# A change to a kernel

A Trainium2 kernel in raw Bass. Each change is traced through the code before it is run; then its result is given, and at the end why.

## The inputs

From the reference program:

~~~python
D_MODEL = 1024
BATCH = 1
SEQ = 256
DEPTH = 2
GRID_W = 64
CTX_LEN = 256
N_MOD = 6
EPS = 1e-6
N_EVEN = (DEPTH + 1) // 2
N_ODD = DEPTH // 2
MLA_HEADS = 8
MLA_NOPE = 64
MLA_ROPE = 32
MLA_V = 64
MLA_Q_RANK = 256
MLA_KV_RANK = 128
MLA_SCALE = (MLA_NOPE + MLA_ROPE) ** -0.5
CONV_CH = 512
CONV_WIDTH = 31
AB_IN = MLA_Q_RANK + MLA_KV_RANK + MLA_ROPE + 2 * CONV_CH
AB_MIX = MLA_HEADS * MLA_V + CONV_CH
ROPE_BASE = 10000.0
Q_BLOCK = 128
HG_HEADS = 8
HG_DK = 128
HG_DV = D_MODEL // HG_HEADS
HG_F = HG_HEADS * HG_DK
HG_V = HG_HEADS * HG_DV
HG_IN = 3 * HG_F + 2 * HG_V
HG_CHUNK = 64
PEER_HEADS = 8
PEER_NKEYS = 128
PEER_EXPERTS = PEER_NKEYS * PEER_NKEYS
PEER_QDIM = 256
PEER_HALF = PEER_QDIM // 2
PEER_TOPK = 16
PEER_BLOCK = 128
kernel_name = 'hybrid_mla_conformer_hgrn2_peer_block'
_drawn_inputs = setup_inputs
def setup_inputs(seed: int = 0) -> dict:
    key = jax.random.key(seed)
    ks = iter(jax.random.split(key, 32))
    def nrm(shape, scale):
        return jax.random.normal(next(ks), shape, jnp.float32) * scale
    def gain(shape):
        return 1.0 + nrm(shape, 0.02)
    d = D_MODEL
    return {
        'x': nrm((BATCH, SEQ, d), 1.0),
        'c': nrm((BATCH, d), 1.0),
        'ctx': nrm((BATCH, CTX_LEN, d), 1.0),
        'c_ctx': nrm((d,), 1.0),
        'ada_w': nrm((DEPTH, d, N_MOD * d), 0.5 * d ** -0.5),
        'ada_b': nrm((DEPTH, N_MOD * d), 0.02),
        'norm1_g': gain((DEPTH, d)),
        'norm2_g': gain((DEPTH, d)),
        'ab_w_in': nrm((N_EVEN, d, AB_IN), d ** -0.5),
        'mla_q_norm_g': gain((N_EVEN, MLA_Q_RANK)),
        'mla_w_uq': nrm((N_EVEN, MLA_Q_RANK, MLA_HEADS * (MLA_NOPE + MLA_ROPE)), MLA_Q_RANK ** -0.5),
        'mla_kv_norm_g': gain((N_EVEN, MLA_KV_RANK)),
        'mla_w_ukv': nrm((N_EVEN, MLA_KV_RANK, MLA_HEADS * (MLA_NOPE + MLA_V)), MLA_KV_RANK ** -0.5),
        'conv_w': nrm((N_EVEN, CONV_WIDTH, CONV_CH), CONV_WIDTH ** -0.5),
        'conv_b': nrm((N_EVEN, CONV_CH), 0.02),
        'conv_ln_g': gain((N_EVEN, CONV_CH)),
        'conv_ln_b': nrm((N_EVEN, CONV_CH), 0.02),
        'ab_w_out': nrm((N_EVEN, AB_MIX, d), AB_MIX ** -0.5),
        'hg_w_in': nrm((N_ODD, d, HG_IN), d ** -0.5),
        'hg_lower_bound': nrm((DEPTH, 2, HG_F), 0.1),
        'hg_norm_g': gain((N_ODD, HG_V)),
        'hg_w_out': nrm((N_ODD, HG_V, d), HG_V ** -0.5),
        'peer_w_q': nrm((DEPTH, d, PEER_HEADS * PEER_QDIM), d ** -0.5),
        'peer_sub_keys': nrm((DEPTH, PEER_HEADS, 2, PEER_NKEYS, PEER_HALF), PEER_HALF ** -0.5),
        'peer_u': nrm((DEPTH, PEER_EXPERTS, d), d ** -0.5),
        'peer_v': nrm((DEPTH, PEER_EXPERTS, d), 0.25),
        'final_norm_g': gain((d,)),
    }
def setup_inputs(seed=0):
    import zlib
    import numpy as np
    out = dict(_drawn_inputs(seed))
    spreads = {}
    factors = {'ctx': 3.041,
     'norm1_g': 5.707,
     'norm2_g': 6.083,
     'mla_q_norm_g': 8.0,
     'mla_kv_norm_g': 8.0,
     'conv_b': 8.0,
     'conv_ln_g': 8.0,
     'conv_ln_b': 8.0,
     'hg_lower_bound': 3.781,
     'hg_norm_g': 8.0,
     'final_norm_g': 2.8}
    for name, (base, spread) in spreads.items():
        noise = np.random.default_rng([zlib.crc32(name.encode()), seed]).standard_normal(out[name].shape)
        drawn = base * np.exp(spread * noise) if base else spread * noise
        out[name] = __import__('jax').numpy.asarray(drawn.astype(out[name].dtype))
    for name, factor in factors.items():
        out[name] = (out[name] * factor).astype(out[name].dtype)
    return out
~~~

## The kernel

This version passes the check below. Parts that the changes do not touch are left out, as marked.

~~~python
import concourse.bass as bass
from concourse import mybir
from contextlib import ExitStack, contextmanager
FP32 = mybir.dt.float32
U32 = mybir.dt.uint32
ALU = mybir.AluOpType
ACT = mybir.ActivationFunctionType
AX = mybir.AxisListType.X
P = 128
D = 1024
KT = D // P
T = 256
# ... lines 13 to 16 left out
NOPE, ROPE, VDIM = 64, 32, 64
# ... lines 18 to 22 left out
CHUNK = 64
TOPK = 16
RING = 4
NEG = -3.0e38
C_ID, C_MASK, C_IOTA, C_COS, C_SIN, C_END = 0, 128, 384, 400, 656, 912
SLOTS = 8
DIAGS = 8
class Chain:
    def __init__(self, eng, sem, base=0):
        self.eng, self.sem, self.base, self.n = eng, sem, base, 0
    def __call__(self, ins):
        self.n += 1
        ins.then_inc(self.sem, 1)
        self.eng.wait_ge(self.sem, self.base + self.n)
def build(nc, t, out):
    with ExitStack() as whole:
        def sem(name):
            return whole.enter_context(nc.semaphore(name))
# ... lines 41 to 49 left out
        def sb(name, shape, dt=FP32, ctx=whole, align=32):
            return ctx.enter_context(nc.sbuf_tensor(name, shape, dt, align_bytes=align))
        def ps(name, shape, ctx):
            return ctx.enter_context(nc.psum_tensor(name, shape, FP32))
        xT = sb("xT", [P, KT, N2])
        cst = sb("cst", [P, C_END])
        ones = sb("ones", [P, P])
        vecs = sb("vecs", [P, 128])
        modT = sb("modT", [P, 2, 6, KT, 2])
        gainT = sb("gainT", [P, 2, 2, KT, 2])
        wring = sb("wring", [P, RING, KT * P])
        ident = cst[:, C_ID:C_ID + P]
        V_N1, V_N2, V_FIN, V_QG, V_KVG, V_CB, V_LNG, V_LNB, V_HGN = 0, 16, 32, 40, 42, 43, 47, 51, 55
        w_loaded = [sem(f"w_loaded{j}") for j in range(RING)]
# ... lines 64 to 67 left out
        first = [sum(n for _, n in lin[:i]) for i in range(len(lin))]
        def load_tile(sp, name, i, g):
            if g >= RING:
                sp.wait_ge(acc_ready, g - (RING - 1))
            sp.dma_start(wring[:, g % RING, :], t[name][i]).then_inc(w_loaded[g % RING], 16)
# ... lines 73 to 81 left out
        def lin_matmuls(pe, which, psum, rhs, n_cols, after=None):
            name, n = lin[which]
            g0 = first[which]
            for i in range(n):
                j = i % RING
                pe.wait_ge(w_loaded[j], 16 * ((g0 + i) // RING + 1))
# ... lines 88 to 100 left out
        def lin_done(eng, which, tiles=None):
            name, n = lin[which]
            eng.wait_ge(acc_free, RING + first[which] + (tiles or n))
# ... lines 104 to 118 stand in the diff
        uv_loaded = [sem(f"uv_loaded{j}") for j in range(SLOTS)]
        def peer_layer(l, sem, hT, beside, output):
            passes = ([(3, T), (4, 0)], [(8, 0)])[l]
            peer_phase(nc, t, sem, sb, ps, xT, modT, cst, ident, l, load_tile, lin_ahead,
                       [(which, first[which], c0) for which, c0 in passes], w_loaded, wring, acc_ready, acc_free, uv_loaded,
# ... lines 124 to 137 left out
        with ExitStack() as c:
            arena = sb("arena", [P, A_END], ctx=c)
            states = arena[:, 0:2 * HEADS * P].rearrange("p (d h n) -> p d h n", d=2, h=HEADS)
            with phase_semaphores() as front_sem:
                front_phase(nc, t, front_sem, sb, ps, xT, modT, gainT, cst, vecs, ones, ident, arena, hT, by_feature, scT, adab,
# ... lines 143 to 169 left out
        def last_companions(sem, turned, xT_done, H2, pY, rest, s_pick, picks, c1):
            gate, gain = hT[:, 0:4, 0:T], hT[:, 4:8, 0:T]
# ... lines 172 to 175 left out
            finish = RowFinish(nc, sem, 1, picks, xT, modT, gainT, vecs, ident, {"gate": gate, "gain": gain}, row,
# ... lines 177 to 179 left out
        def output(sem, sides, pY, pqs, pt, uv, diag, small, H2, qT, S, keys, s_keys, s_sc, s_sce):
# ... lines 181 to 184 left out
            return RowOutput(nc, t, sem, xT, modT, gainT, vecs, ones, ident, hT[:, :, 0:T], by_feature, xT[:, :, T:N2], V_HGN,
# ... lines 186 to 188 left out
def front_phase(nc, t, sem, sb, ps, xT, modT, gainT, cst, vecs, ones, ident, arena, hT, mixc, scT, adab, convw, mod_finish,
                first, w_loaded, wring, acc_ready, acc_free, load_tile, lin_ahead, cols):
    V_N1, V_QG, V_KVG, V_CB, V_LNG, V_LNB = cols
    CX = slice(T, N2)
    XX = slice(0, T)
# ... lines 194 to 200 stand in the diff
    with ExitStack() as c:
        h1 = sb("h1", [P, KT, N2], ctx=c)
        Qc = sb("Qc", [P, HEADS, T], ctx=c)
# ... lines 204 to 212 stand in the diff
        prob = sb("prob", [P, 2, T], ctx=c)
        probT = sb("probT", [P, 2, T], ctx=c)
        O = sb("O", [P, 2, HEADS * VDIM], ctx=c)
# ... lines 216 to 218 left out
        lat_sq = O[:].rearrange("p m n -> p (m n)")[:, 0:3 * T].rearrange("p (k n) -> p k n", k=3)
        lat_rs = probT
        cv_sq = latc
        pl = [ps(f"f_pl{x}", [P, 2, T], c) for x in two]
        A = [ps(f"f_a{x}", [P, 512], c) for x in two]
        B = [ps(f"f_b{x}", [P, 512], c) for x in two]
        po = ps("f_po", [P, 512], c)
        pc = ps("f_pc", [P, 512], c)
        s_xT = [sem(f"f_xT{x}") for x in two]
# ... lines 228 to 235 stand in the diff
        l_sq, l_sum, l_rs, l_root = (sem(f"f_l_{x}") for x in ("sq", "sum", "rs", "root"))
        q_q, q_k, q_v, q_qe, q_ke, q_ve = (sem(f"f_{x}") for x in ("q", "k", "v", "qe", "ke", "ve"))
        at = {x: sem(f"f_at_{x}") for x in ("s", "mx", "nmx", "exp", "t", "copied", "o", "rd", "norm")}
        g_gated, g_conv = sem("f_gated"), sem("f_conv")
        o_t, o_te, c_sum, c_step, c_sq, c_root, c_mix = (
            sem(f"f_{x}") for x in ("ot", "ote", "csum", "cstep", "csq", "croot", "cmix"))
# ... lines 242 to 245 left out
        def _(sp):
            sp.dma_start(scT[:], t["cT"]).then_inc(s_cond, 16)
            sp.dma_start(aw[0], t["ada_w"][0]).then_inc(a_loaded[0], 16)
# ... lines 249 to 261 stand in the diff
            sp.dma_start(convw[:], t["conv_w"]).then_inc(s_w, 16)
            for i in range(RING, 2 * PAIRS):
                load_tile(sp, "w_in", i, first[0] + i)
            for i in range(2 * PAIRS):
                load_tile(sp, "w_in", i, first[1] + i)
            for i in range(KT):
                load_tile(sp, "w_out", i, first[2] + i)
            lin_ahead(sp, 2)
        @block.gpsimd
# ... lines 271 to 291 stand in the diff
            else:
                eng.wait_ge(p_loaded[slot[g]], 16 * sum(slot[x] == slot[g] for x in range(4, g + 1)))
# ... lines 294 to 322 stand in the diff
                    pe.wait_ge(n_sq, KT * (1 - who) + k + 1)
                    last = mm(to, ones[:], sq[who][:, k, :], start=(k == 0), stop=(k == KT - 1))
                last.then_inc(n_sum, 1)
            def tile(seq, i, ks):
                g = first[seq] + i
                if ks[0] == 0:
                    pe.wait_ge(w_loaded[g % RING], 16 * (g // RING + 1))
                    if i % 2 == 0:
                        pe.wait_ge(acc_free, g + 2)
                for k in ks:
                    if seq == 0 and i == 0:
                        pe.wait_ge(n_ha if k % 2 == 0 else n_hv, k // 2 + 1)
                    if seq == 1 and i == 0:
                        pe.wait_ge(n_ha, 4 + k + 1)
# ... lines 337 to 345 left out
                if ks[-1] == KT - 1:
                    last.then_inc(acc_ready, 1)
            whole = range(KT)
            def pair(p):
                tile(0, 2 * p, whole)
# ... lines 351 to 377 stand in the diff
            for q in range(4):
                if q >= 2:
                    pe.wait_ge(q_qe, q - 1)
                    pe.wait_ge(q_ke, q)
                for i in two:
                    h = 2 * q + i
                    for k in two:
                        last = mm(A[q % 2][:, i * T:(i + 1) * T], wuq[:, k, h * P:(h + 1) * P], latc[:, k, :],
# ... lines 386 to 389 left out
                for i in two:
                    h = 2 * q + i
                    last = mm(B[q % 2][0:NOPE, i * T:(i + 1) * T], wuk[:, h // 4, h % 4 * NOPE:(h % 4 + 1) * NOPE],
                              latc[:, 2, :], start=True, stop=True)
                last.then_inc(q_k, 1)
            for m in two:
                pe.wait_ge(q_qe, 3 + m)
                mm(A[m][:], latc[:, 2, m * P:(m + 1) * P], wuv, start=True, stop=True).then_inc(q_v, 1)
# ... lines 398 to 410 stand in the diff
                        pe.wait_ge(at["exp"], u - 1)
                    mm(A[u % 2][:, 0:T], Qc[0:QK, h, m * P:(m + 1) * P], Kc[0:QK, h, :], start=True, stop=True).then_inc(at["s"], 1)
# ... lines 413 to 422 left out
                if u >= 2:
# ... lines 424 to 428 left out
                    for j in two:
                        last = mm(po[:, v % 2 * VDIM:(v % 2 + 1) * VDIM], probT[:, v % 2, j * P:(j + 1) * P],
# ... lines 431 to 436 stand in the diff
                for m in two:
                    last = nc.tensor.transpose(B[k // 2][:, k % 2 * T + m * P:k % 2 * T + (m + 1) * P],
                                               O[:, m, k * P:(k + 1) * P], ident)
                if k % 2 == 1:
                    last.then_inc(o_t, 1)
            pe.wait_ge(g_conv, CONV_T * TAPS)
# ... lines 443 to 471 stand in the diff
            def square(who):
# ... lines 473 to 485 stand in the diff
            gain0 = gainT[:, 0, 0]
            lats, gates, gated = (latc, latx), (sgc, sgx), (gatedc, gatedx)
            def take(seq, p):
                g = first[seq] + 2 * p
                act.wait_ge(acc_ready, g + 2)
                src = pl[g // 2 % 2]
                if p < 2:
                    a.copy(lats[seq][:, 2 * p:2 * p + 2, :], src[:]).then_inc(e_in, 1)
                    act.wait_ge(e_in, 10 * seq + p + 1)
                else:
# ... lines 496 to 502 stand in the diff
                act.sem_inc(acc_free, 2)
# ... lines 504 to 527 stand in the diff
            take(0, 2)
            act.wait_ge(l_rs, 2)
            a.activation(lat_rs[:], lat_rs[:], ACT.Sqrt).then_inc(l_root, 1)
            take(0, 3)
            take(0, 4)
            for q in range(4):
                act.wait_ge(q_q, q + 1)
                a.copy(Qc[0:QK, 2 * q:2 * q + 2, :].rearrange("p h n -> p (h n)"), A[q % 2][0:QK, :]).then_inc(q_qe, 1)
                act.wait_ge(q_k, q + 1)
                a.copy(Kc[0:NOPE, 2 * q:2 * q + 2, :].rearrange("p h n -> p (h n)"), B[q % 2][0:NOPE, :]).then_inc(q_ke, 1)
# ... lines 538 to 543 stand in the diff
                    act.wait_ge(at["mx"], u + 1)
                    x = u % 2
# ... lines 546 to 552 left out
                if 1 <= u <= len(UNITS):
# ... lines 554 to 557 left out
                    a.copy(probT[:, v % 2, :], B[v % 2][:, 0:T]).then_inc(at["copied"], 1)
# ... lines 559 to 568 left out
            for k in two:
                act.wait_ge(o_t, k + 1)
                a.copy(mixc[:, 2 * k:2 * k + 2, :].rearrange("p k n -> p (k n)"), B[k][:]).then_inc(o_te, 1)
            for i in range(CONV_T):
                act.wait_ge(c_step, i + 1)
                a.activation(cv_sq[:, i, :], convc[:, i, :], ACT.Square).then_inc(c_sq, 1)
            act.wait_ge(c_step, 5)
            a.activation(rs[:, CX], rs[:, CX], ACT.Sqrt).then_inc(c_root, 1)
            for i in range(CONV_T):
# ... lines 578 to 592 stand in the diff
        @block.vector
# ... lines 594 to 618 stand in the diff
                dve.wait_ge(n_sum, n + 1)
                own = slice(who * T, (who + 1) * T)
                v.tensor_scalar(rs[:, own], B[1][:, own], 1.0 / D, EPS, ALU.mult, ALU.add).then_inc(n_rs, 1)
# ... lines 622 to 624 left out
                for k in range(KT):
                    v.tensor_tensor(h1[:, k, own], xT[:, k, own], rs[:, own], ALU.mult).then_inc(n_y, 1)
# ... lines 627 to 629 left out
            def taps(count):
                for _ in range(count):
                    n = conv["n"]
                    if n >= CONV_T * TAPS:
                        return
                    conv["n"] += 1
                    half, n2 = divmod(n, 2 * TAPS)
                    u, i = n2 // 2, 2 * half + n2 % 2
                    if u == 0:
                        if i % 2 == 0:
                            dve.wait_ge(e_in, 2 + 2 * i + 4)
                            gate(gatedc, sgc, i)
                            gate(gatedc, sgc, i + 1)
                        dve.wait_ge(g_gated, i + 1)
                        if n == 0:
                            dve.wait_ge(s_w, 64)
                        v.tensor_scalar(convc[:, i, :], gatedc[:, i, 0:T], convw[:, i, 0:1], vecs[:, V_CB + i:V_CB + i + 1],
                                        ALU.mult, ALU.add).then_inc(g_conv, 1)
                    else:
                        dve.wait_ge(g_conv, n - 1)
                        v.scalar_tensor_tensor(out=convc[:, i, :], in0=gatedc[:, i, u:u + T], scalar=convw[:, i, u:u + 1],
# ... lines 651 to 668 stand in the diff
            dve.wait_ge(l_root, 1)
            for k in range(3):
                if k != 1:
                    v.reciprocal(lat_rs[:, k // 2, :], lat_rs[:, k // 2, :]).then_inc(l_rs, 1)
# ... lines 673 to 680 stand in the diff
                    dve.wait_ge(at["s"], u + 1)
# ... lines 682 to 688 stand in the diff
                    if w >= 2:
                        dve.wait_ge(at["norm"], w - 1)
                    v.reciprocal(mx[:, 6 + w % 2:7 + w % 2], mx[:, 4 + w % 2:5 + w % 2]).then_inc(at["rd"], 1)
            taps(CONV_T * TAPS)
            dve.wait_ge(c_sum, 1)
            for i in range(CONV_T):
                v.scalar_tensor_tensor(out=convc[:, i, :], in0=A[0][:, 0:T], scalar=-1.0 / 512, in1=convc[:, i, :],
# ... lines 696 to 699 left out
            v.reciprocal(rs[:, CX], rs[:, CX]).then_inc(c_step, 1)
# ... lines 701 to 707 stand in the diff
                    g = first[2] + i
                    dve.wait_ge(acc_ready, first[2] + 2 * p + 2)
                    v.scalar_tensor_tensor(out=xT[:, i, CX], in0=pl[g // 2 % 2][:, i % 2, :], scalar=modT[:, 0, 2, i, 1:2],
                                           in1=xT[:, i, CX], op0=ALU.mult, op1=ALU.add).then_inc(r_out, 1)
# ... lines 712 to 725 stand in the diff
            v.reciprocal(rs[:, XX], rs[:, XX]).then_inc(r_rs, 1)
# ... lines 727 to 735 stand in the diff
                v.tensor_scalar(own, own, gainT[:, 0, 1, k, 1:2], modT[:, 0, 3, k, 1:2], ALU.mult, ALU.add)
def peer_phase(nc, t, sem, sb, ps, xT, modT, cst, ident, l, load_tile, lin_ahead, passes,
               w_loaded, wring, acc_ready, acc_free, uv_loaded, hT, Y, beside, output):
# ... lines 739 to 750 left out
    two = range(2)
# ... lines 752 to 756 left out
        which, g0, c0 = passes[h // HEADS]
# ... lines 758 to 761 left out
    with ExitStack() as c:
# ... lines 763 to 793 left out
        s_tr, s_tre, s_sc, s_sce, s_top, s_hot, s_exp, s_den, s_gate = (
# ... lines 795 to 813 left out
        def _(sp):
# ... lines 815 to 847 left out
        def _(pool):
# ... lines 849 to 862 left out
        def _(pe):
# ... lines 864 to 954 left out
        def _(act):
# ... lines 956 to 1016 left out
        def _(dve):
# ... lines 1018 to 1105 left out
            def take(s):
                b = s % BLOCKS
                dve.wait_ge(s_pick, (s + 1) * TOPK)
                v.tensor_copy(Y[:, b, :], pY[:, b, :]).then_inc(s_copied, 1)
            def residual(s, half):
# ... lines 1111 to 1113 left out
                who = span.start // T
# ... lines 1115 to 1168 left out
        self.out_cols, self.junk, self.ident, self.ones, self.ss, self.ms, self.spread = out_cols, junk, ident, ones, ss, ms, spread
# ... lines 1170 to 1207 left out
    def affine(self, eng, b, k, banks, to, gain, shift):
        eng.wait_ge(self.turned, 2 * b + k // 4 + 1)
        own = banks[k // 4][:, k % 4 * P:(k % 4 + 1) * P]
        if eng is self.nc.scalar:
            eng.activation(to, own, ACT.Identity, scale=gain, bias=shift).then_inc(self.h_act, 1)
        else:
            eng.tensor_scalar(to, own, gain, shift, ALU.mult, ALU.add).then_inc(self.h_dve, 1)
def feature_rows(nc, bank, half, column, ident):
    for k in range(4):
        last = nc.tensor.matmul(bank[:, k * P:(k + 1) * P], column(4 * half + k).broadcast_to([P, P]), ident,
                                start=True, stop=True)
# ... lines 1219 to 1225 left out
        self.nc, self.l, self.picks, self.xT, self.modT, self.gainT, self.vecs, self.ident = (
            nc, l, picks, xT, modT, gainT, vecs, ident)
        self.rows, self.row, self.banks, self.s_pick, self.context, self.final = rows, row, banks, s_pick, context, final
# ... lines 1229 to 1232 left out
    def column(self, x):
        return (lambda k: self.modT[:, self.l, 5, k, 0:1]) if x == 0 else (lambda k: self.vecs[:, self.final[0] + k:self.final[0] + k + 1])
# ... lines 1235 to 1330 left out
        self.nc, self.t, self.modT, self.gainT, self.vecs, self.ones, self.ident = nc, t, modT, gainT, vecs, ones, ident
# ... lines 1332 to 1334 left out
        self.on = uv[:, 1, :].rearrange("p (h n) -> p h n", n=T)
        self.late = uv[:, SLOTS - 2:SLOTS, :].rearrange("p s (k n) -> p (s k) n", n=D)
        self.rs, self.hT, self.H2, self.qT, self.S, self.keys = small, hT, H2, qT, S, keys
        self.s_keys, self.s_sc, self.s_sce, self.out_first, self.q_first = s_keys, s_sc, s_sce, first[7], first[8]
        self.w_loaded, self.wring, self.acc_ready, self.acc_free, self.load_tile, self.row = (
            w_loaded, wring, acc_ready, acc_free, load_tile, row)
        self.pq = pq_bank.rearrange("p (a n) -> p a n", a=2)
        self.psc = pq_bank.rearrange("p (b i n) -> p b i n", b=2, i=2)
        self.wide = (banks[0], banks[1], pq_bank)
# ... lines 1344 to 1357 left out
        nc, mm, row = self.nc, self.nc.tensor.matmul, self.row
# ... lines 1359 to 1534 left out
class TargetMixer:
# ... lines 1536 to 1540 left out
        self.nc, self.t, self.xT, self.modT, self.gainT, self.cst = nc, t, xT, modT, gainT, cst
        self.vecs, self.ones, self.ident, self.scT, self.convw = vecs, ones, ident, scT, convw
        self.mod_finish, self.cols = mod_finish, cols
# ... lines 1544 to 1557 left out
        self.aw = arena[:, A_K:A_K + KT * 512].rearrange("p (x n) -> p x n", x=2)
        self.rows = arena[:, A_V:A_V + 512]
# ... lines 1560 to 1569 left out
        self.w_loaded = [sem(f"tm_w{j}") for j in range(2)]
# ... lines 1571 to 1573 left out
        self.m_used, self.m_done, self.m_rows, self.m_turned, self.m_zero, self.m_fin = (
            sem(f"tm_m_{x}") for x in ("used", "done", "rows", "turned", "zero", "fin"))
# ... lines 1576 to 1607 left out
        mm, transpose = self.nc.tensor.matmul, self.nc.tensor.transpose
# ... lines 1609 to 1744 left out
    def scalar(self, act, n):
        a = self.nc.scalar
        b0, b1 = self.b
        V_QG, V_KVG, V_CB, V_LNG, V_LNB = self.cols
# ... lines 1749 to 1841 left out
    def vector(self, dve, n):
        v = self.nc.vector
        b0, b1 = self.b
        V_QG, V_KVG, V_CB, V_LNG, V_LNB = self.cols
# ... lines 1846 to 1939 left out
        for first, layer, parts, after in ((0, 0, (5,), 2), (0, 1, (0, 1), 6)):
# ... lines 1941 to 1944 left out
class ContextStates:
# ... lines 1946 to 1950 left out
        self.nc, self.t, self.xT, self.modT, self.gainT, self.ones, self.ident = nc, t, xT, modT, gainT, ones, ident
# ... lines 1952 to 2000 left out
    def tensor(self, pe, n):
        mm = self.nc.tensor.matmul
# ... lines 2003 to 2009 left out
        for q, at in self.place(n):
            if 0 <= at < 36 and at % 3 == 0:
                x, half = at // 6, at // 3 % 2
                i = 6 * q + x
                to = (self.turned, self.b[1], self.b[0])[x // 2][:, (x % 2) * T:(x % 2 + 1) * T]
# ... lines 2015 to 2037 left out
            for d in range(2):
# ... lines 2039 to 2054 left out
                if at == 46 + 5 * d:
# ... lines 2056 to 2061 left out
                    for hh in range(2):
                        for ch in range(4):
                            rows = slice(CHUNK * (ch % 2), CHUNK * (ch % 2 + 1))
# ... lines 2065 to 2111 left out
    def vector(self, dve, n):
# ... lines 2113 to 2157 left out
        for q, at in self.place(n):
            for d in range(2):
# ... lines 2160 to 2163 left out
                first = self.E.rearrange("p (c n) -> p c n", n=CHUNK)[:, :, chunk:chunk + 1]
# ... lines 2165 to 2193 left out
                for hh in range(2):
                    if at == 48 + 5 * d + hh:
                        dve.wait_ge(self.ds, 2 * q + d + 1)
                        dve.wait_ge(self.step, done + 7)
                        to = self.states[:, d, 2 * q + hh, :]
# ... lines 2199 to 2209 left out
def hgrn_phase(nc, t, sem, sb, ps, xT, modT, cst, vecs, ones, ident, load_tile, lin_loads, lin_ahead, first, lin_matmuls,
# ... lines 2211 to 2213 left out
    with ExitStack() as c:
        OT, gated, hT, sq = Q, xT[:, :, T:N2], hT2[:, :, T:N2], hT2[:, :, 0:T]
        AHEAD = 2
        with ExitStack() as c1:
# ... lines 2218 to 2226 left out
            s = {x: sem(f"gla_{x}") for x in ("zero", "pt", "kot", "pa", "am", "ds", "c", "o", "oc", "ex", "qk", "kin", "dec")}
# ... lines 2228 to 2255 left out
            with ExitStack() as c2:
                wi = sb("wi", [P, KT, 512], ctx=c2)
                starts = sb("starts", [P, T], mybir.dt.bfloat16, ctx=c2)
                aw = arena[:, 2 * HEADS * P:2 * HEADS * P + 2 * KT * 512].rearrange("p (j n) -> p j n", j=2)
                part = sb("h_part", [P, 3, 512], ctx=c2)
                pl = ps("plh", [P, RING, 512], c2)
                pm = ps("pmh", [P, 512], c2)
                m_loaded = [sem(f"h_aw{j}") for j in two]
                m_part, m_used, m_turned, m_fin = (sem(f"h_m_{x}") for x in ("part", "used", "turned", "fin"))
# ... lines 2265 to 2269 left out
                def _(sp):
# ... lines 2271 to 2280 left out
                def _(pool):
# ... lines 2282 to 2292 left out
                def _(pe):
# ... lines 2294 to 2314 left out
                def _(act):
# ... lines 2316 to 2337 left out
                def _(dve):
                    chain = Chain(dve, s_lb)
                    v = nc.vector
                    def products(lo, hi):
                        for x in range(lo, hi):
                            n, k = divmod(x, KT)
                            w, to = aw[:, n % 2, k * 512:(k + 1) * 512], part[:, n % 3, :]
# ... lines 2345 to 2349 left out
                            else:
                                dve.wait_ge(m_part, x)
                                ins = v.scalar_tensor_tensor(out=to, in0=w, scalar=scT[:, k, 0:1], in1=to,
                                                             op0=ALU.mult, op1=ALU.add)
                            ins.then_inc(m_part, 1)
                            if k == KT - 1:
                                dve.wait_ge(m_part, x + 1)
# ... lines 2357 to 2364 left out
                    for d in two:
                        dve.wait_ge(s_ln, d + 1)
                        way = slice(None) if d == 0 else slice(None, None, -1)
                        for i in range(d * HEADS, (d + 1) * HEADS):
                            last = v.tensor_tensor_scan(bs[:, i, way], starts[:], F[:, i, way], 0.0, ALU.mult, ALU.add)
                        chain(last)
                        chain(v.tensor_tensor(chunks(F, d), last_col(d).broadcast_to([P, HEADS * CHUNKS, CHUNK]),
# ... lines 2372 to 2378 stand in the diff
                koT = [[sb(f"koT{e}{d}", [P, 2, P], ctx=c2) for d in two] for e in two]
                ST = [[sb(f"ST{e}{d}", [P, 3, P], ctx=c2) for d in two] for e in two]
# ... lines 2381 to 2386 left out
                def _(pool):
# ... lines 2388 to 2390 left out
                def _(act):
                    for h in range(HEADS + 1):
                        if h < HEADS:
                            for d in two:
# ... lines 2395 to 2397 left out
                                nc.scalar.copy(koT[h % 2][d][:], pK[d][:]).then_inc(s["kot"], 1)
# ... lines 2399 to 2405 left out
                def _(dve):
# ... lines 2407 to 2434 left out
                def _(pe):
# ... lines 2436 to 2462 left out
                    for h in range(HEADS):
# ... lines 2464 to 2473 left out
                        for d in two:
                            pe.wait_ge(s["kot"], 2 * h + d + 1)
                            for i in range(3):
                                ch = ORDER[d][i]
                                rows = slice(CHUNK * (ch % 2), CHUNK * (ch % 2 + 1))
# ... lines 2479 to 2486 left out
def host_arrays(a):
# ... lines 2488 to 2528 left out
    cst = np.zeros((P, C_END), np.float32)
# ... lines 2530 to 2556 left out
~~~

## The check

Each version is built for the chip and then run in the instruction-level simulator with its race detector on. The run must end, and the outputs must be finite and agree with the reference within bounds. A version can fail by a data race, a semaphore race, a deadlock, NaN or inf, wrong values, a read of memory that it has not written, or a refusal by the build. The simulator fills memory that was never written with NaN and refuses most reads of bytes that still belong to an earlier tile. The race detector takes semaphore waits and drains, with what follows from them, as order. Queue order serves between TensorE's matmuls and transposes, except in the row-tile case below; on another engine it does not order a compute instruction's write after an earlier compute instruction's read, whatever the distance. It also counts as data races, when nothing orders them, two engines on one PSUM bank and 32-partition quadrant, reads included; two matmuls from different row tiles of one tiling mode into one bank and quadrant; and two Pool instructions in which different Q7 cores both read or both write the same 16 partitions, the cores being counted from each operand's start partition. A wait on an engine's compute instruction covers its earlier compute instructions. Most reads of SBUF or PSUM bytes last written under another tensor's name are refused, padding included.

## Change 1, to the kernel above

~~~diff
--- before.py
+++ after.py
@@ -104,15 +104,15 @@
         scT = sb("scT", [P, KT, 2])
         adab = sb("adab", [P, 2, MOD_TILES])
         convw = sb("convw", [P, CONV_T, TAPS])
-        def mod_finish(chain, l, parts, columns, who=2):
-            n0, n = parts[0] * KT, len(parts) * KT
-            chain(nc.vector.tensor_tensor(modT[:, l].rearrange("p m k c -> p (m k) c")[:, n0:n0 + n, 0:who], columns,
-                                          adab[:, l, n0:n0 + n].unsqueeze(2).broadcast_to([P, n, who]), ALU.add))
+        def mod_finish(chain, l, parts, columns, who=slice(0, 2)):
+            n0, n, wide = parts[0] * KT, len(parts) * KT, who.stop - who.start
+            chain(nc.vector.tensor_tensor(modT[:, l].rearrange("p m k c -> p (m k) c")[:, n0:n0 + n, who], columns,
+                                          adab[:, l, n0:n0 + n].unsqueeze(2).broadcast_to([P, n, wide]), ALU.add))
             for w in range(2):
                 if 3 * w + 1 in parts:
-                    gain = vecs[:, (V_N1, V_N2)[w] + 8 * l:][:, 0:8].unsqueeze(2).broadcast_to([P, KT, who])
+                    gain = vecs[:, (V_N1, V_N2)[w] + 8 * l:][:, 0:8].unsqueeze(2).broadcast_to([P, KT, wide])
                     chain(nc.vector.scalar_tensor_tensor(
-                        out=gainT[:, l, w, :, 0:who], in0=modT[:, l, 3 * w + 1, :, 0:who], scalar=1.0, in1=gain,
+                        out=gainT[:, l, w, :, who], in0=modT[:, l, 3 * w + 1, :, who], scalar=1.0, in1=gain,
                         op0=ALU.add, op1=ALU.mult))
         norms = {"done": 0}
         sq_ready, sum_ready, rs_ready, y_ready, root_ready = (sem(f"norm_{x}") for x in ("sq", "sum", "rs", "y", "root"))
@@ -194,7 +194,9 @@
     two = range(2)
     PAIRS = 6
     UNITS = [(m, h) for m in two for h in range(HEADS)]
-    BY_VECTOR, BY_TENSOR = [0, 4, 5, 7, 8], [1, 2, 3, 6, 9]
+    BY_TENSOR = [0, 2, 6, 9]
+    TASKS = [(1, 1), (3, 1), (1, 0), (3, 0)] + [(g, who) for g in (4, 5, 7, 8) for who in (1, 0)]
+    PARTS = 3
     Kc, Kx, V, latx, gatedx, convx, ring = arena_mixer(arena)
     wuq = ring[:].rearrange("p j n -> p (j n)").rearrange("p (k n) -> p k n", k=2)
     wuk, wuv = hT[:, 0:2, XX], hT[:, 2:4, XX]
@@ -204,9 +206,8 @@
         rs = sb("f_rs", [P, N2], ctx=c)
         awr = sb("aw", [P, 3, KT * 512], ctx=c)
         aw = [awr[:, 0, :], awr[:, 1, :], awr[:, 2, :], arena[:, 0:KT * 512]]
-        slot = {0: 0, 1: 1, 2: 2, 3: 3, 4: 0, 5: 1, 6: 2, 7: 0, 8: 1, 9: 2}
-        part = sb("mod_part", [P, 2, 512], ctx=c)
-        rows = sb("mod_rows", [P, 512], ctx=c)
+        slot = {0: 0, 1: 1, 2: 2, 3: 3, 4: 0, 5: 2, 6: 1, 7: 0, 8: 2, 9: 1}
+        part = sb("mod_part", [P, PARTS, 512], ctx=c)
         latc = sb("latc", [P, 4, T], ctx=c)
         gatedc = sb("gatedc", [P, CONV_T, T + 2 * HALO], ctx=c)
         convc = sb("convc", [P, CONV_T, T], ctx=c)
@@ -228,8 +229,7 @@
         s_const, s_cond, s_sc, s_w, s_zero = (sem(f"f_{x}") for x in ("const", "cond", "sc", "w", "zero"))
         a_loaded = [sem(f"f_aw{j}") for j in range(4)]
         p_loaded = [sem(f"f_paw{j}") for j in range(3)]
-        m_part, m_vector, m_tensor, m_rows, m_rturned, m_pturned, m_fin = (
-            sem(f"f_m_{x}") for x in ("part", "vector", "tensor", "rows", "rturned", "pturned", "fin"))
+        m_part, m_vector, m_tensor, m_pturned, m_fin = (sem(f"f_m_{x}") for x in ("part", "vector", "tensor", "pturned", "fin"))
         n_sq, n_sum, n_rs, n_root, n_y, n_ha, n_hv = (
             sem(f"f_n_{x}") for x in ("sq", "sum", "rs", "root", "y", "ha", "hv"))
         e_in = sem("f_in")
@@ -249,13 +249,15 @@
             sp.dma_start(aw[1], t["ada_w"][1]).then_inc(a_loaded[1], 16)
             sp.dma_start(xT[:, :, CX], t["xT"][:, :, CX]).then_inc(s_xT[1], 16)
             sp.dma_start(aw[2], t["ada_w"][2]).then_inc(a_loaded[2], 16)
-            sp.dma_start(cst[:], t["consts"]).then_inc(s_const, 16)
+            sp.dma_start(aw[3], t["ada_w"][3]).then_inc(a_loaded[3], 16)
             sp.dma_start(vecs[:, 0:63], t["vecs"]).then_inc(s_const, 16)
             sp.dma_start(adab[:].rearrange("p l n -> p (l n)"), t["ada_b"]).then_inc(s_const, 16)
-            sp.dma_start(aw[3], t["ada_w"][3]).then_inc(a_loaded[3], 16)
+            for i in range(2):
+                load_tile(sp, "w_in", i, first[0] + i)
             sp.dma_start(xT[:, :, XX], t["xT"][:, :, XX]).then_inc(s_xT[0], 16)
-            for i in range(RING):
+            for i in range(2, RING):
                 load_tile(sp, "w_in", i, first[0] + i)
+            sp.dma_start(cst[:], t["consts"]).then_inc(s_const, 16)
             sp.dma_start(wuq, t["w_uq"]).then_inc(s_w, 16)
             sp.dma_start(wuk, t["w_uk"].rearrange("p (a n) -> p a n", a=2)).then_inc(s_w, 16)
             sp.dma_start(wuv, t["w_uv"].rearrange("p (a n) -> p a n", a=2)).then_inc(s_w, 16)
@@ -271,21 +273,21 @@
         def _(pool):
             g = nc.gpsimd
             g.memset(ones[:], 1.0).then_inc(s_zero, 1)
-            g.memset(rows[:], 0.0).then_inc(s_zero, 1)
             g.memset(gatedc[:], 0.0).then_inc(s_zero, 1)
             g.memset(gatedx, 0.0).then_inc(s_zero, 1)
-            pool.wait_ge(m_vector, 1)
+            pool.wait_ge(m_tensor, 1)
+            pool.wait_ge(w_loaded[RING - 1], 16)
             pool.dma_start(aw[0], t["ada_w"][4]).then_inc(p_loaded[0], 16)
-            pool.wait_ge(m_tensor, 1)
-            pool.dma_start(aw[1], t["ada_w"][5]).then_inc(p_loaded[1], 16)
             pool.wait_ge(m_tensor, 2)
-            pool.dma_start(aw[2], t["ada_w"][6]).then_inc(p_loaded[2], 16)
-            pool.wait_ge(m_vector, 2)
+            pool.dma_start(aw[2], t["ada_w"][5]).then_inc(p_loaded[2], 16)
+            pool.wait_ge(m_vector, 3)
+            pool.dma_start(aw[1], t["ada_w"][6]).then_inc(p_loaded[1], 16)
+            pool.wait_ge(m_vector, 6)
             pool.dma_start(aw[0], t["ada_w"][7]).then_inc(p_loaded[0], 16)
-            pool.wait_ge(m_vector, 3)
-            pool.dma_start(aw[1], t["ada_w"][8]).then_inc(p_loaded[1], 16)
-            pool.wait_ge(m_tensor, 4)
-            pool.dma_start(aw[2], t["ada_w"][9]).then_inc(p_loaded[2], 16)
+            pool.wait_ge(m_vector, 8)
+            pool.dma_start(aw[2], t["ada_w"][8]).then_inc(p_loaded[2], 16)
+            pool.wait_ge(m_tensor, 3)
+            pool.dma_start(aw[1], t["ada_w"][9]).then_inc(p_loaded[1], 16)
         def landed(eng, g):
             if g < 4:
                 eng.wait_ge(a_loaded[slot[g]], 16)
@@ -294,29 +296,23 @@
         @block.tensor
         def _(pe):
             mm = nc.tensor.matmul
-            def modulate(i, to, ks):
+            def column(g, q):
+                return pc[:, 8 * g + 2 * q:8 * g + 2 * q + 2] if g < 6 else A[1][:, 8 * (g - 6) + 2 * q:8 * (g - 6) + 2 * q + 2]
+            def modulate(i, qs=range(4)):
                 g = BY_TENSOR[i]
-                if ks[0] == 0:
+                if qs[0] == 0:
                     landed(pe, g)
-                for k in ks:
-                    last = mm(to[0:2, :], scT[:, k, :], aw[slot[g]][:, k * 512:(k + 1) * 512],
-                              start=(k == 0), stop=(k == KT - 1))
-                if ks[-1] == KT - 1:
+                for q in qs:
+                    for k in range(KT):
+                        last = mm(column(g, q), aw[slot[g]][:, k * 512 + q * P:k * 512 + (q + 1) * P], scT[:, k, :],
+                                  start=(k == 0), stop=(k == KT - 1))
+                if qs[-1] == 3:
                     last.then_inc(m_tensor, 1)
-            def turn_rows(i):
-                g = BY_TENSOR[i]
-                pe.wait_ge(m_rows, i + 1)
+            def turn_part(j):
+                g, who = TASKS[j]
+                pe.wait_ge(m_vector, j + 1)
                 for q in range(4):
-                    last = mm(pc[:, 8 * g + 2 * q:8 * g + 2 * q + 2], rows[:, q * P:(q + 1) * P], ident[:, 0:2],
-                              start=True, stop=True)
-                last.then_inc(m_rturned, 1)
-            def turn_part(i):
-                g = BY_VECTOR[i]
-                pe.wait_ge(m_vector, i + 1)
-                for q in range(4):
-                    for x in two:
-                        last = mm(pc[:, 8 * g + 2 * q + x:8 * g + 2 * q + x + 1], part[:, x, q * P:(q + 1) * P],
-                                  ones[:, 0:1], start=True, stop=True)
+                    last = mm(column(g, q)[:, who:who + 1], part[:, j % PARTS, q * P:(q + 1) * P], ones[:, 0:1], start=True, stop=True)
                 last.then_inc(m_pturned, 1)
             def sums(who, to):
                 for k in range(KT):
@@ -351,27 +347,25 @@
                 tile(0, 2 * p + 1, whole)
             pe.wait_ge(s_sc, 1)
             pe.wait_ge(s_cond, 16)
-            modulate(0, A[0], whole)
-            pe.wait_ge(s_zero, 2)
+            modulate(0)
+            pe.wait_ge(s_zero, 1)
             sums(1, B[1][:, CX])
-            modulate(1, A[1], whole)
-            pe.wait_ge(s_const, 48)
-            turn_rows(0)
-            modulate(2, B[0], whole)
-            turn_rows(1)
+            modulate(1)
+            turn_part(0)
+            turn_part(1)
+            pair(0)
+            pair(1)
             pe.wait_ge(n_rs, 1)
             sums(0, B[1][:, XX])
-            turn_part(0)
-            turn_rows(2)
-            pair(0)
-            pair(1)
             pair(2)
             pe.wait_ge(l_sq, 1)
             for k in two:
                 mm(A[0][:, 0:T], ones[:], lat_sq[:, k, :], start=(k == 0), stop=(k == 1))
             mm(A[0][:, T:N2], ones[:], lat_sq[:, 2, :], start=True, stop=True).then_inc(l_sum, 1)
+            pe.wait_ge(m_fin, 2)
+            turn_part(2)
             pair(3)
-            turn_part(1)
+            turn_part(3)
             pair(4)
             pe.wait_ge(s_w, 64)
             pe.wait_ge(l_rs, 5)
@@ -398,13 +392,16 @@
             pair(5)
             pe.wait_ge(q_ke, 5)
             pe.wait_ge(q_ve, 2)
-            pe.wait_ge(m_vector, 3)
-            turn_part(2)
+            pe.wait_ge(m_fin, 4)
+            turn_part(4)
+            turn_part(5)
             for u in range(len(UNITS) + 2):
                 def fill(n):
                     if u < len(UNITS):
                         for x in range(6 * u + 2 * n, 6 * u + 2 * n + 2):
                             tile(1, x // KT, [x % KT])
+                if u == 12:
+                    turn_part(6)
                 if u < len(UNITS):
                     m, h = UNITS[u]
                     if u >= 2:
@@ -431,6 +428,7 @@
                                   V[:, j, h * VDIM:(h + 1) * VDIM], start=(j == 0), stop=(j == 1))
                     last.then_inc(at["o"], 1)
                 fill(2)
+            turn_part(7)
             pe.wait_ge(at["norm"], len(UNITS))
             pe.wait_ge(at["copied"], len(UNITS))
             for k in range(4):
@@ -443,29 +441,26 @@
             for i in range(CONV_T):
                 last = mm(A[0][:, 0:T], ones[:], convc[:, i, :], start=(i == 0), stop=(i == CONV_T - 1))
             last.then_inc(c_sum, 1)
-            modulate(3, A[1], range(4))
+            modulate(2, range(2))
             for i in range(CONV_T):
                 pe.wait_ge(c_sq, i + 1)
                 last = mm(po[:, 0:T], ones[:], cv_sq[:, i, :], start=(i == 0), stop=(i == CONV_T - 1))
             last.then_inc(c_sum, 1)
-            modulate(3, A[1], range(4, KT))
+            modulate(2, range(2, 4))
             for half in two:
                 for i in range(4):
                     tile(2, i, range(4 * half, 4 * half + 4))
-            pe.wait_ge(m_fin, 3)
-            turn_rows(3)
             for i in range(4, KT):
                 tile(2, i, whole)
-                if i == 5:
-                    turn_part(3)
-            modulate(4, A[1], range(4))
+                if i >= 5:
+                    turn_part(3 + i)
+            modulate(3, range(2))
             for k in range(KT):
                 pe.wait_ge(r_sq, k + 1)
                 last = mm(A[0][:, 0:T], ones[:], h1[:, k, XX], start=(k == 0), stop=(k == KT - 1))
             last.then_inc(r_sum, 1)
-            modulate(4, A[1], range(4, KT))
-            turn_part(4)
-            turn_rows(4)
+            modulate(3, range(2, 4))
+            turn_part(11)
         @block.scalar
         def _(act):
             a = nc.scalar
@@ -473,13 +468,6 @@
                 act.wait_ge(s_xT[who], 16)
                 for k in range(KT):
                     a.activation(sq[who][:, k, :], xT[:, k, who * T:(who + 1) * T], ACT.Square).then_inc(n_sq, 1)
-            def take_rows(i, bank):
-                act.wait_ge(m_tensor, i + 1)
-                if i == 0:
-                    act.wait_ge(s_zero, 2)
-                else:
-                    act.wait_ge(m_rturned, i)
-                a.copy(rows[0:2, :], bank[0:2, :]).then_inc(m_rows, 1)
             def affine(k, who):
                 part_ = h1[:, k, who * T:(who + 1) * T]
                 return a.activation(part_, part_, ACT.Identity, scale=gain0[:, k, who:who + 1], bias=modT[:, 0, 0, k, who:who + 1])
@@ -496,7 +484,7 @@
                     i = p - 2
                     if seq == 0 and i == 0:
                         act.wait_ge(n_sum, 1)
-                    act.wait_ge(s_zero, 4)
+                    act.wait_ge(s_zero, 3)
                     a.activation(gates[seq][:, i, :], src[:, 0, :], ACT.Sigmoid).then_inc(e_in, 1)
                     a.copy(gated[seq][:, i, HALO:HALO + T], src[:, 1, :]).then_inc(e_in, 1)
                     act.wait_ge(e_in, 10 * seq + 2 + 2 * i + 2)
@@ -504,24 +492,18 @@
             act.wait_ge(s_cond, 16)
             a.activation(scT[:], scT[:], ACT.Silu).then_inc(s_sc, 1)
             square(1)
-            take_rows(0, A[0])
             act.wait_ge(n_rs, 1)
             a.activation(rs[:, CX], rs[:, CX], ACT.Sqrt).then_inc(n_root, 1)
-            take_rows(1, A[1])
-            square(0)
-            take_rows(2, B[0])
             act.wait_ge(m_fin, 2)
             for k in range(0, KT, 2):
                 act.wait_ge(n_y, k + 1)
                 affine(k, 1).then_inc(n_ha, 1)
+            take(0, 0)
+            square(0)
+            take(0, 1)
+            a.activation(lat_sq, latc[:, 0:3, :], ACT.Square).then_inc(l_sq, 1)
             act.wait_ge(n_rs, 3)
             a.activation(rs[:, XX], rs[:, XX], ACT.Sqrt).then_inc(n_root, 1)
-            take(0, 0)
-            for k in range(KT):
-                act.wait_ge(n_y, KT + k + 1)
-                affine(k, 0).then_inc(n_ha, 1)
-            take(0, 1)
-            a.activation(lat_sq, latc[:, 0:3, :], ACT.Square).then_inc(l_sq, 1)
             act.wait_ge(s_w, 64)
             rope_rows = slice(NOPE, QK)
             a.copy(Kc[rope_rows], latc[rope_rows, 3, :].unsqueeze(1).broadcast_to([ROPE, HEADS, T])).then_inc(q_ke, 1)
@@ -538,6 +520,10 @@
             for m in two:
                 act.wait_ge(q_v, m + 1)
                 a.copy(V[:, m, :], A[m][:]).then_inc(q_ve, 1)
+            act.wait_ge(m_fin, 4)
+            for k in range(KT):
+                act.wait_ge(n_y, KT + k + 1)
+                affine(k, 0).then_inc(n_ha, 1)
             take(0, 5)
             for u in range(len(UNITS) + 2):
                 if u < len(UNITS):
@@ -578,15 +564,13 @@
                 act.wait_ge(c_step, 7 + i)
                 a.activation(mixc[:, 4 + i, :], convc[:, i, :], ACT.Silu, scale=vecs[:, V_LNG + i:V_LNG + i + 1],
                              bias=vecs[:, V_LNB + i:V_LNB + i + 1]).then_inc(c_mix, 1)
-            take_rows(3, A[1])
             act.wait_ge(acc_ready, first[2])
             for k in range(KT):
                 act.wait_ge(r_out, k + 1)
                 a.activation(h1[:, k, XX], xT[:, k, CX], ACT.Square).then_inc(r_sq, 1)
             act.wait_ge(r_rs, 1)
             a.activation(rs[:, XX], rs[:, XX], ACT.Sqrt).then_inc(r_root, 1)
-            take_rows(4, A[1])
-            act.wait_ge(m_fin, 5)
+            act.wait_ge(m_fin, 7)
             for k in range(0, KT, 2):
                 act.wait_ge(r_y, k + 1)
                 a.activation(hT[:, k, CX], hT[:, k, CX], ACT.Identity, scale=gainT[:, 0, 1, k, 1:2], bias=modT[:, 0, 3, k, 1:2])
@@ -594,25 +578,27 @@
         def _(dve):
             v = nc.vector
             fin = Chain(dve, m_fin)
-            counts = {"part": 0, "groups": 0}
-            def modulate(i, xs):
-                g = BY_VECTOR[i]
-                for x in xs:
-                    k, who = divmod(x, 2)
-                    if x == 0:
+            mods = {"n": 0}
+            def modulate(count):
+                for _ in range(count):
+                    n = mods["n"]
+                    mods["n"] += 1
+                    j, k = divmod(n, KT)
+                    g, who = TASKS[j]
+                    if k == 0:
                         landed(dve, g)
-                        if i >= 1:
-                            dve.wait_ge(m_pturned, i)
-                    w, to = aw[slot[g]][:, k * 512:(k + 1) * 512], part[:, who, :]
+                        if j >= PARTS:
+                            dve.wait_ge(m_pturned, j - PARTS + 1)
+                    w, to = aw[slot[g]][:, k * 512:(k + 1) * 512], part[:, j % PARTS, :]
                     if k == 0:
                         ins = v.tensor_scalar(to, w, scT[:, k, who:who + 1], None, ALU.mult)
                     else:
-                        dve.wait_ge(m_part, 2 * KT * i + x - 1)
+                        dve.wait_ge(m_part, n)
                         ins = v.scalar_tensor_tensor(out=to, in0=w, scalar=scT[:, k, who:who + 1], in1=to,
                                                      op0=ALU.mult, op1=ALU.add)
                     ins.then_inc(m_part, 1)
-                    if x == 2 * KT - 1:
-                        dve.wait_ge(m_part, 2 * KT * (i + 1))
+                    if k == KT - 1:
+                        dve.wait_ge(m_part, n + 1)
                         dve.sem_inc(m_vector, 1)
             def normalize(who):
                 n = 1 - who
@@ -651,18 +637,20 @@
                                                in1=convc[:, i, :], op0=ALU.mult, op1=ALU.add).then_inc(g_conv, 1)
             dve.sem_inc(acc_free, RING)
             dve.wait_ge(s_sc, 1)
-            modulate(0, range(2 * KT))
+            modulate(KT)
             normalize(1)
-            dve.wait_ge(m_pturned, 1)
-            dve.wait_ge(m_rturned, 3)
-            dve.wait_ge(s_const, 48)
-            mod_finish(fin, 0, (0, 1), pc[:, 0:32].rearrange("p (n c) -> p n c", c=2))
+            modulate(KT)
+            dve.wait_ge(m_pturned, 2)
+            dve.wait_ge(m_tensor, 2)
+            dve.wait_ge(s_const, 32)
+            early = pc[:, 0:32].rearrange("p (n c) -> p n c", c=2)
+            mod_finish(fin, 0, (0, 1), early[:, :, 1:2], who=slice(1, 2))
             for k in range(1, KT, 2):
                 own = h1[:, k, CX]
                 dve.wait_ge(n_y, k + 1)
                 v.tensor_scalar(own, own, gainT[:, 0, 0, k, 1:2], modT[:, 0, 0, k, 1:2], ALU.mult, ALU.add).then_inc(n_hv, 1)
+            modulate(2 * KT)
             normalize(0)
-            modulate(1, range(2 * KT))
             dve.wait_ge(l_sum, 1)
             v.tensor_scalar(lat_rs[:, 0, :], A[0][:, 0:T], 1.0 / 256, EPS, ALU.mult, ALU.add).then_inc(l_rs, 1)
             v.tensor_scalar(lat_rs[:, 1, :], A[0][:, T:N2], 1.0 / 128, EPS, ALU.mult, ALU.add).then_inc(l_rs, 1)
@@ -673,8 +661,10 @@
                     dve.wait_ge(l_rs, (3, 0, 6)[k])
                 v.scalar_tensor_tensor(out=latc[:, k, :], in0=latc[:, k, :], scalar=vecs[:, V_QG + k:V_QG + k + 1],
                                        in1=lat_rs[:, k // 2, :], op0=ALU.mult, op1=ALU.mult).then_inc(l_rs, 1)
-            modulate(2, range(2 * KT))
-            taps(60)
+            dve.wait_ge(m_pturned, 4)
+            mod_finish(fin, 0, (0, 1), early[:, :, 0:1], who=slice(0, 1))
+            modulate(2 * KT)
+            taps(44)
             for u in range(len(UNITS) + 2):
                 if u < len(UNITS):
                     x = u % 2
@@ -682,7 +672,8 @@
                     if u >= 2:
                         dve.wait_ge(at["nmx"], u - 1)
                     v.reduce_max(mx[:, x:x + 1], A[x][:, 0:T], AX).then_inc(at["mx"], 1)
-                    taps(4)
+                    taps(5)
+                    modulate(1)
                 if u >= 2:
                     w = u - 2
                     dve.wait_ge(at["exp"], w + 1)
@@ -701,7 +692,7 @@
             dve.wait_ge(c_step, 6)
             for i in range(CONV_T):
                 v.tensor_tensor(convc[:, i, :], convc[:, i, :], rs[:, CX], ALU.mult).then_inc(c_step, 1)
-            dve.wait_ge(m_pturned, 3)
+            dve.wait_ge(m_pturned, 8)
             mod_finish(fin, 0, (2,), pc[:, 32:48].rearrange("p (n c) -> p n c", c=2))
             def outputs(p):
                 for i in (2 * p, 2 * p + 1):
@@ -712,14 +703,13 @@
                 dve.wait_ge(r_out, 2 * p + 2)
                 dve.sem_inc(acc_free, 2)
             outputs(0)
-            modulate(3, range(0, 8))
+            modulate(8)
             outputs(1)
-            modulate(3, range(8, 16))
-            modulate(4, range(0, 2))
+            modulate(10)
             outputs(2)
-            modulate(4, range(2, 10))
+            modulate(8)
             outputs(3)
-            modulate(4, range(10, 16))
+            modulate(6)
             dve.wait_ge(r_sum, 1)
             v.tensor_scalar(rs[:, XX], A[0][:, 0:T], 1.0 / D, EPS, ALU.mult, ALU.add).then_inc(r_rs, 1)
             dve.wait_ge(r_root, 1)
@@ -727,9 +717,9 @@
             dve.wait_ge(r_rs, 2)
             for k in range(KT):
                 v.tensor_tensor(hT[:, k, CX], xT[:, k, CX], rs[:, XX], ALU.mult).then_inc(r_y, 1)
-            dve.wait_ge(m_pturned, 5)
-            dve.wait_ge(m_rturned, 5)
-            mod_finish(fin, 0, (3, 4), pc[:, 48:80].rearrange("p (n c) -> p n c", c=2))
+            dve.wait_ge(m_pturned, 12)
+            dve.wait_ge(m_tensor, 4)
+            mod_finish(fin, 0, (3, 4), A[1][:, 0:32].rearrange("p (n c) -> p n c", c=2))
             dve.wait_ge(r_y, KT)
             for k in range(1, KT, 2):
                 own = hT[:, k, CX]
@@ -2372,7 +2362,7 @@
                                               chunks(bs, d), ALU.subtract))
                     products(48, 64)
                     dve.wait_ge(m_turned, len(LATER))
-                    mod_finish(Chain(dve, m_fin), 1, (2, 3, 4, 5), pm[:, 0:32].unsqueeze(2), who=1)
+                    mod_finish(Chain(dve, m_fin), 1, (2, 3, 4, 5), pm[:, 0:32].unsqueeze(2), who=slice(0, 1))
                     for h in range(AHEAD):
                         queries_keys(dve, h)
             with ExitStack() as c2:
~~~

### Trace

1. The hunks, in order.
 - `mod_finish`: `who` becomes a column slice.
 - `TASKS`, `BY_TENSOR`, `PARTS`, `slot`: new split of the ten weight groups. `rows` is dropped, and `part` grows from 2 to 3 slots of 512 (net SBUF unchanged).
 - Semaphores `m_rows` and `m_rturned` are dropped.
 - sp: `aw[3]` moves earlier, `consts` later, and tiles 0 and 1 go before x.
 - pool: one memset fewer; group loads 4 to 9 get new waits.
 - pe: `modulate` writes columns of `pc` or `A[1]`; `turn_part` is per task; sums and pairs are reordered.
 - act: `take_rows` is removed; `square(0)` and the `affine(k, 0)` loop move.
 - dve: `modulate(count)`; `mod_finish` is split by who.
 - hgrn: `who=slice(0, 1)`.

2. `mod_finish` shapes. With `who=slice(1, 2)`, the output is [P,16,1], `early[:, :, 1:2]` is [P,16,1] and the bias broadcast has wide 1. The gain covers `gainT[:, l, w, :, who]`, [P,8,1]. The hgrn call passes [P,32,1]. Shapes agree.

3. Group coverage. The tensor groups are 0, 2, 6, 9; the vector groups are 1, 3, 4, 5, 7, 8. Together they make ten. Tasks: j=0 (1,1), 1 (3,1), 2 (1,0), 3 (3,0), 4 and 5 (4), 6 and 7 (5), 8 and 9 (7), 10 and 11 (8). Groups 0 to 3 are parts 0 and 1 (`pc` 0:32), 4 and 5 are part 2 (`pc` 32:48), 6 to 9 are parts 3 and 4 (`A[1]` 0:32).

4. Weight slots. Group 4 goes into slot 0 after group 0 (`m_tensor`≥1). Group 5 goes into slot 2 after group 2 (`m_tensor`≥2). Group 6 goes into slot 1 after group 1, whose last task is j=2, hence `m_vector`≥3. Group 7 goes into slot 0 after group 4 (j=5, ≥6). Group 8 goes into slot 2 after group 5 (j=7, ≥8). Group 9 goes into slot 1 after group 6 (third tensor group, ≥3). `landed` counts: group 7 in slot 0 needs 32, 8 in slot 2 needs 32, 9 in slot 1 needs 32, and 4, 5, 6 need 16. Each follows the pool issue order on its slot.

5. Is `aw[3]` in the arena overwritten by `latx`, `gatedx` or K buffers before task 3 finishes reading? `aw[3]` is `arena[:, 0:4096]`. The old code read group 3 on pe as its third tensor group, before the pairs; now vector reads it through task 3. Pool's `g.memset(gatedx, 0.0)` was ungated against it before, so `gatedx` lies outside. First writers of arena regions (`Kx`, `V`, `latx`, `convx`, `ring`): `latx` comes in `take(1, ...)` after `take(0,5)`. `wuq = ring` is loaded by sp after `cst`; `ring` was likewise loaded ungated after `aw[3]` before, and no printed wait stood between them. So `ring` must be disjoint from `aw[3]`. `V` is written by act after `q_v`; `Kc` by act after `s_w`.

6. Does `Kc` or `V` overlap columns 0:4096, with group 3 read on vector at that time? `a.copy(Kc[rope_rows], ...)` waits on `s_w` 64, and the old act had passed `m_fin` 2 beforehand, which covered group 3. Now `m_fin` 2 covers only tasks 0 and 1. Vector's order is `modulate(2 * KT)` (tasks 2, 3), `normalize(0)`, then the `l_sum` steps. Act reaches the rope copy after `l_sq` and after `act.wait_ge(n_rs, 3)`. `n_rs` counts: `normalize(1)` makes the first increment and a reciprocal the second, so 3 is the first instruction of `normalize(0)`, issued after task 3's `dve.wait_ge(m_part, n + 1)`. So every read of `aw[3]` precedes the copy of `Kc`, and `V` follows later. The `take(0, 0)` and `take(0, 1)` copies write `latc`, outside the arena. This closes.

7. `sq` buffers. `square(0)` is now after `take(0,0)`. The definition of `sq` is left out. In the old code `square(0)` ran after `n_root` of `rs[CX]`, so `sq[0]` did not depend on `n_sum` beyond `n_rs` 1. If `sq[0]` shares storage with something live later, such as `gatedc`, `Qc` or `prob`, then earlier unordered uses matter; moved later, `square(0)` precedes `Qc` copies still in act order, and pe `sums(0)` ends before pair(2). First foreign writer by act: `take(0,1)` into `latc`, then `lat_sq` in `O`, with `lat_rs = probT`. In the old order `take(0,0)` came after `n_rs` 3, that is after `n_sum` 2, so `sq[0]` was free before `latc` was written. Now `take(0,0)` writes `latc[:, 0:2]` before `square(0)` and `take(0,1)` writes `latc[:, 2:4]` before `n_sum` 2 is waited. If `sq[0]` lay in `latc`, values would be clobbered. Candidates of size [P,8,256] are `Qc`, `Kc`, `Kx`, or `h1`'s; `latc` at [P,4,256] is too small. `O` is [P,2,512], half the size too. `sq[0]` therefore fits neither buffer, though a view of an arena part remains possible.

8. An arena view: could `sq[who]` overlap `aw[3]`? The old `square(1)` and `square(0)` ran while `aw[3]` was loading or being read, with no printed wait, so both lie outside. `sq` could be `hT` or `Qc`; `wuk, wuv = hT[...XX]` are loaded by sp without a gate on `n_sum`, so a `hT[:, :, XX]` place would already race. `Qc` is written after `q_q`, behind `l_rs` 5, behind vector's `normalize(0)`, which follows `n_sum` 2. Closed there.

9. PSUM banks. `sums(0, B[1][:, XX])` waits `n_rs` 1, the reader of `B[1][:, CX]`. Pe writes tasks 2 and 3 into `pc` while vector's `mod_finish` reads `pc`: `pe.wait_ge(m_fin, 2)` stands before `turn_part(2)`. Does `m_fin` 2 cover all `pc` reads? `mod_finish` for (0,1) has two chains: w=0 has 1 in parts, w=1 has 4 not. The first chain reads `pc`, so 2 total. The second call gives 4, (2,) gives 5, and (3,4) gives 7. `act.wait_ge(m_fin, 7)` agrees. Before `turn_part(4)` pe waits `m_fin` 4. Vector's read at `m_pturned` 2 and `m_tensor` 2: next pe writes to `pc` wait. At `m_pturned` 4 likewise. At `m_pturned` 8, no further task writes `pc` (8 onward go to `A[1]`).

10. `A[1]` late. `modulate(2)` writes `A[1]` after `at["copied"]` and `c_sum`. Attention's last reader of `A[1]` is exp of u=15, before copied. Vector reads it only after `m_pturned` 12 and `m_tensor` 4; pe's `modulate(3)` and `turn_part(11)` precede those. Each matmul group completes its 8-step accumulation before the next start, so a cleared has_written bit in the bank harms nothing, since completed data stay, as the Trainium skill's PSUM page states.

11. Deadlock walk. Pe: `modulate(0)`, sums(1), `modulate(1)`, `turn_part(0)`, `turn_part(1)`. Vector: task 0, normalize(1) (needs act root), task 1. Good. pair(0) needs `n_ha`, `n_hv`, made after `m_fin` 2. sums(0) needs `n_sq` 16; act runs `take(0,0)` then `square(0)`. pe has pair(0), pair(1) done first: pair(1) needs `acc_free` from init for 4 tiles; fine. pair(2) tile 4 needs `acc_free` 6 = 4+2 from `take(0,0)`. `take(0,2)` needs pair(2). `l_sq` after `take(0,1)`, `l_sum` next, vector's lat steps after `normalize(0)`, which needs `n_sum` 2 and `n_root` 2. Act waits `n_rs` 3, available. `turn_part(2)`, pair(3) tile 6 needs `acc_free` 8; `turn_part(3)` needs `m_vector` 4, set before `normalize(0)`. Vector's `m_pturned` 4 comes after lat steps, needing `l_root` from act after `take(0,2)`. Fine. Pair(5), tile 10, needs `acc_free` 12 from `take(0,3)`. `turn_part(4)` and (5) need `m_vector` 6: vector's `modulate(2 * KT)` after `mod_finish`, with task 4 needing `m_pturned` 2 and task 5 needing 3.

12. Loop. `modulate(1)` for u=0..15 gives tasks 6 and 7. Pe `turn_part(6)` at u=12 needs `m_vector` 7, reached on vector after u=7. Task 7 finishes at vector u=15, which needs only `at["s"]` 16; pe's `turn_part(7)` comes after the loop. Pool's group 5 load needs `m_tensor` 2. Group 4 waits `w_loaded[3]` 16. Taps: 44+80=124=4·31 and the tail drains. Fills for seq 1 wait `n_ha` 4+k+1 ≤ 12; act now gives it after `m_fin` 4, before `take(0,5)`. Vector's gate on `e_in` holds in `taps(44)`: i=2 tap start at n=62 falls in the loop, and `e_in` 10 needs `take(0,5)`, independent of vector.

13. Tail. Tasks 8 to 11 are 32 steps: 8+10+8+6=32. Task 8 landing: group 7 waits `m_vector` 6. Pe turns task 8 at i=5, 9 at 6, 10 at 7. Task 9 ends at 16 of the 18 steps issued before `outputs(2)`, and pe's i=6 needs `acc_free` for pair 3 after `outputs(1)`. At i=6 pe waits for pair 1 freed. Does `turn_part(9)` precede tile 7? Yes, and `m_vector` 10 arrives before `outputs(2)`, which needs tiles 4, 5 only. `turn_part(10)` needs task 10, ending at step 24, steps 18+8=26, after `outputs(2)`. Task 11 needs `m_pturned` 9. Closed.

14. `rs` and `ident`. `s_const` 32 is waited, but three DMAs increment `s_const`: vecs, adab, and now cst last. Vector's wait at 32 can be met by partial counts: three DMAs on sp share it, so cst's engines may supply increments while vecs' or adab's shares are outstanding. The Trainium skill's DMA page says completion is not FIFO per issuing engine and that two DMAs in flight on one semaphore may let a wait pass before the first has landed. Does a wait hold cst back? Before it on sp come tiles `range(2, RING)`; `load_tile` waits only for g≥4, so tiles 0 to 3 do not wait. Nothing orders cst's issue after vector's wait. The old code waited for the full 48.

15. Consequence. The wait `dve.wait_ge(s_const, 32)` can be met by increments of vecs and cst or adab and cst, so `mod_finish` reads `adab` and `vecs` without a proven order. It is the sole early wait on vecs. The x transfer and tiles lie between in issue order, so finite values in the simulator may be right, but the order is unproved, which is what the check's semaphore rule counts.

16. Weighing. The weight slots, PSUM turns and counts close. The open one is `s_const`: 32 out of 48 on three concurrent sp transfers, a wait that different increments can meet. The forecast is a semaphore race, found at vector's `dve.wait_ge(s_const, 32)` or reported as its data race on `adab`; the former is the more direct name.

Verdict before the run: it fails with a semaphore race (chance of passing: 14 in 100).

### Result

The version failed with a semaphore race.

~~~text
SemaphoreRace: DVE (I-1389) waits for semaphore $121 f_const >= 32, which can be met by SP (I-58) (incremented it to 16), SP (I-59) (incremented it to 32) and also by SP (I-59) (incremented it to 32), SP (I-65) (incremented it to 48): on hardware the wait may pass after either.
~~~

## Trying a fix

Step 14 found it: I-58, I-59 and I-65 are likely `vecs`, `adab` and `cst`, and I-1389 is vector's wait for 32. A repair must order `cst` after both counted increments and restore a wait for 48 before `ident` is read, since change 1 removed the tensor engine's.

~~~diff
--- before.py
+++ after.py
@@ -258,4 +258,5 @@
             for i in range(2, RING):
                 load_tile(sp, "w_in", i, first[0] + i)
+            sp.wait_ge(s_const, 32)
             sp.dma_start(cst[:], t["consts"]).then_inc(s_const, 16)
             sp.dma_start(wuq, t["w_uq"]).then_inc(s_w, 16)
@@ -369,4 +370,5 @@
             pair(4)
             pe.wait_ge(s_w, 64)
+            pe.wait_ge(s_const, 48)
             pe.wait_ge(l_rs, 5)
             for q in range(4):
~~~

The third increment is now issued only after both earlier ones have arrived, so 32 has a single meaning and 48 stays the total. The new wait on sp needs only transfers already issued, and the one on pe needs a transfer issued before the `s_w` loads, so neither can close a cycle. The remaining risk is a second fault hidden behind the race, in arena overlap or in a left-out reader of `cst`; it is moderate. Chance of passing: 80 in 100.

The patched version passed the check.

The run confirms that holding consts back settles the wait at 32; the patched version was not run on a chip. The "must" of the try is too strict: to order `cst` after vector's wait, or to give it a semaphore of its own, would also settle that wait. The patch cures the fault and keeps the late place of `cst`. `cst` and all that sp issues after it now wait for the first two `s_const` loads. No run tested `pe.wait_ge(s_const, 48)` alone, so the need for it is not proven, as some readers of `ident` are left out.

## Why change 1 failed

The rule that decides is that a wait below the sum of its semaphore's DMA increments is sound only if the uncounted increment is ordered after the wait, or after the increments that it counts. It comes from the message and from the Trainium skill's DMA page: completion is not FIFO per issuing engine. Before the change the printed waits asked for all three loads. A chip could read stale `vecs` or `adab`; not run.

The trace in hindsight. Step 14 decided it. Two remarks are false without harm. Step 12 says that the end of task 7 needs only `at["s"]` 16, but vector reaches it past the waits on `at["nmx"]` and on the `at["exp"]` of earlier turns as well; `turn_part(7)` stands behind the whole loop, so this closes no cycle. Step 12 also calls `take(0,5)` independent of vector, but act reaches it only past `act.wait_ge(m_fin, 4)` and the `n_y` waits, which vector meets before `taps(44)`, so no cycle arises. Recounted: `m_fin` 2, 4, 5, 7; taps 44 + 80 = 124; tail 8 + 10 + 8 + 6 = 32. Step 6's second `n_rs` increment, step 7's place of `sq` and step 10's last reader of `A[1]` rest on left-out lines. Step 14 announces `ident` but never traces the removed `pe.wait_ge(s_const, 48)`; the patched version has it again, not at the old place but before the query loop. The patched version keeps the slot, PSUM and task schedule, so those doubts are settled for the simulator only.

To carry over. When a wait stands below the sum of all DMA increments on its semaphore, check whether every DMA left out of the count is held back until after that wait or until the counted increments have arrived; issue order on one queue does not do it.
